# A change to a kernel

A Trainium2 kernel in raw Bass. Each change is traced through the code before it is run; then its result is given, and at the end why.

## The inputs

From the reference program:

~~~python
D_MODEL = 2048
BATCH = 1
SEQ = 128
DEPTH = 1
DEC_BATCH = 1
DEC_SEQ = 512
PAST_LEN = 128
GRID_W = 64
NA_HEADS = 8
NA_HEAD_DIM = 64
NA_WIDTH = NA_HEADS * NA_HEAD_DIM
NA_WIN_ROWS = 8
NA_WIN_COLS = 16
SG_GROUPS = 4
SG_GROUP_DIM = 128
SG_WIDTH = SG_GROUPS * SG_GROUP_DIM
SG_CHUNK = 128
RW_HEADS = 16
RW_HEAD_DIM = 64
RW_WIDTH = RW_HEADS * RW_HEAD_DIM
DECAY_LORA = 64
AAA_LORA = 64
GATE_LORA = 128
N_EXPERTS = 16
D_EXPERT = 1024
CAPACITY_FACTOR = 2
N_MOD = 6
NORM_EPS = 1e-6
GN_EPS = 64e-5
IN_COLS = 3 * NA_WIDTH + 2 * SG_WIDTH + 3 * RW_WIDTH + DECAY_LORA + AAA_LORA + GATE_LORA
kernel_name = 'hybrid_diffusion_natten_sgu_rwkv7_ec_step'
_drawn_inputs = setup_inputs
def setup_inputs(seed: int = 0) -> dict:
    key = jax.random.key(seed)
    ks = iter(jax.random.split(key, 40))
    L, D = DEPTH, D_MODEL
    def nrm(shape, scale):
        return scale * jax.random.normal(next(ks), shape, jnp.float32)
    return {
        'x_prompt': nrm((BATCH, SEQ, D), 1.0),
        'x_sample': nrm((DEC_BATCH, DEC_SEQ, D), 1.0),
        'cache_k': nrm((DEC_BATCH, L, PAST_LEN, NA_HEADS, NA_HEAD_DIM), 1.0),
        'cache_v': nrm((DEC_BATCH, L, PAST_LEN, NA_HEADS, NA_HEAD_DIM), 1.0),
        'state_wkv': nrm((DEC_BATCH, L, 2, RW_HEADS, RW_HEAD_DIM, RW_HEAD_DIM), 1.0),
        'c': nrm((DEC_BATCH, D), 1.0),
        'c_ctx': nrm((D,), 1.0),
        'w_ada': nrm((L, D, N_MOD * D), 0.5 * D ** -0.5),
        'b_ada': nrm((L, N_MOD * D), 0.02),
        'g_pre_mix': 1.0 + nrm((L, D), 0.02),
        'g_post_mix': 1.0 + nrm((L, D), 0.02),
        'g_pre_ffn': 1.0 + nrm((L, D), 0.02),
        'g_post_ffn': 1.0 + nrm((L, D), 0.02),
        'w_in': nrm((L, D, IN_COLS), D ** -0.5),
        'na_rpb': nrm((L, NA_HEADS, 2 * NA_WIN_ROWS - 1, 2 * NA_WIN_COLS - 1), 0.1),
        'sg_gain': 1.0 + nrm((L, SG_WIDTH), 0.02),
        'sg_w': nrm((L, SG_GROUPS, SG_CHUNK, SG_CHUNK), SG_CHUNK ** -0.5),
        'sg_b': 1.0 + nrm((L, SG_GROUPS, SG_CHUNK), 0.02),
        'rw_w0': jax.random.uniform(next(ks), (L, 2, RW_WIDTH), jnp.float32, -5.0, 0.0),
        'rw_w2': nrm((L, 2, DECAY_LORA, RW_WIDTH), 0.1 * DECAY_LORA ** -0.5),
        'rw_a0': nrm((L, 2, RW_WIDTH), 0.1),
        'rw_a2': nrm((L, 2, AAA_LORA, RW_WIDTH), 0.5 * AAA_LORA ** -0.5),
        'rw_g2': nrm((L, GATE_LORA, RW_WIDTH), GATE_LORA ** -0.5),
        'rw_kk': 0.85 + nrm((L, RW_WIDTH), 0.02),
        'rw_ka': 1.0 + nrm((L, RW_WIDTH), 0.02),
        'rw_rk': nrm((L, RW_HEADS, RW_HEAD_DIM), 0.1),
        'rw_ln_w': 1.0 + nrm((L, RW_WIDTH), 0.02),
        'rw_ln_b': nrm((L, RW_WIDTH), 0.02),
        'w_out': nrm((L, D, D), D ** -0.5),
        'w_router': nrm((L, D, N_EXPERTS), D ** -0.5),
        'w_gate': nrm((L, N_EXPERTS, D, D_EXPERT), D ** -0.5),
        'w_up': nrm((L, N_EXPERTS, D, D_EXPERT), D ** -0.5),
        'w_down': nrm((L, N_EXPERTS, D_EXPERT, D), D_EXPERT ** -0.5),
    }
def setup_inputs(seed=0):
    import zlib
    import numpy as np
    out = dict(_drawn_inputs(seed))
    spreads = {}
    factors = {'g_post_mix': 2.748,
     'g_post_ffn': 8.0,
     'na_rpb': 4.195,
     'sg_gain': 4.995,
     'sg_b': 3.567,
     'rw_w2': 6.546,
     'rw_kk': 3.505,
     'rw_ln_w': 4.347,
     'rw_ln_b': 8.0}
    for name, (base, spread) in spreads.items():
        noise = np.random.default_rng([zlib.crc32(name.encode()), seed]).standard_normal(out[name].shape)
        drawn = base * np.exp(spread * noise) if base else spread * noise
        out[name] = __import__('jax').numpy.asarray(drawn.astype(out[name].dtype))
    for name, factor in factors.items():
        out[name] = (out[name] * factor).astype(out[name].dtype)
    return out
~~~

## The kernel

This version passes the check below. Parts that the changes do not touch are left out, as marked.

~~~python
from contextlib import ExitStack
import numpy as np
import concourse.bass as bass
from concourse import mybir
F32 = mybir.dt.float32
ALU = mybir.AluOpType
ACT = mybir.ActivationFunctionType
AX_X = mybir.AxisListType.X
P = 128
D = 2048
KD = D // P
TP, TS = 128, 512
T = TP + TS
NT = T // P
GRID_W, NAH, DH = 64, 8, 64
# ... lines 16 to 19 left out
CK = 64
NCK = T // CK
NCP = TP // CK
NE, DE = 16, 1024
# ... lines 24 to 29 left out
NR = 2 * (TS // GRID_W) - 1
ZQ, ZK, ZU, ZR, ZKC, ZV, ZX = 0, 4, 8, 12, 20, 28, 36
# ... lines 32 to 34 left out
        self.eng, self.sem, self.n = eng, sem, 0
# ... lines 36 to 39 left out
def dram_ap(ap, offset, dims):
    return bass.AP(tensor=ap.tensor, offset=ap.offset + offset, ap=[list(d) for d in dims])
def bcast_rows(ap, offset, n, rows=P):
    return dram_ap(ap, offset, [[0, rows], [1, n]])
def block_modulation(nc, c, c_ctx, w_ada, b_ada, g_pre, vectors, rpb, x_prompt, x_sample, w_in, ident_d, par_d,
                     ident, cond_t, table, hT, gsc, shift, ring_in, w_got):
    NB, TILES = 8, 4
    GC = NB * 512
    RING = 4
    NV = sum(v_rows for _, v_rows in vectors)
    NR_ALL = NV + 3 * KD
    WB = 256
    X_AFTER = [0, 3, 6, 9, 12]
    X_TURN = [2, 5, 8, 11, 14]
    with ExitStack() as ctx:
        def sb(name, shape):
            return ctx.enter_context(nc.sbuf_tensor(name, shape, F32))
        def sem(name):
            return nc.alloc_semaphore(name)
        cond = sb("ada_cond", [2 * KD, P])
        cond_s = sb("ada_cond_silu", [2 * KD, P])
        cond_w = sb("ada_cond_w", [P, KD, 32])
        ring = sb("ada_ring", [P, RING, GC])
        rows = sb("ada_rows", [P, 2, 512])
# ... lines 64 to 68 left out
        acc = ctx.enter_context(nc.psum_tensor("ada_acc", [P, NB // TILES, 512], F32))
        turn = ctx.enter_context(nc.psum_tensor("ada_turn", [P, 512], F32))
        xps = ctx.enter_context(nc.psum_tensor("ada_xps", [P, 4, 512], F32))
# ... lines 72 to 77 left out
        ss_done, rs_done, turned, h_act, h_dve = (sem("ada_" + n) for n in ("ss", "rs", "xturned", "hact", "hdve"))
# ... lines 79 to 134 left out
        def _(pe):
            pe.wait_ge(silu_done, 1)
            pe.wait_ge(ident_made, 2)
            pe.transpose(turn[:, 0:2 * KD], cond_s[:], ident[0:2 * KD, 0:2 * KD]).then_inc(cond_turned, 1)
            pe.wait_ge(cond_ready, 2)
            pe.wait_ge(vec_in, 16 * (len(vectors) + 2))
            pe.transpose(turn[:, 2 * KD:2 * KD + NR_ALL], vrow[:], ident[0:NR_ALL, 0:NR_ALL]).then_inc(par_turned, 1)
            for k in range(KD):
                pe.wait_ge(w_in_sem[k % RING], 16 * (k // RING + 1))
                for b in range(NB):
                    mm = pe.matmul(acc[32 * (b % TILES):32 * (b % TILES) + 32, b // TILES, :], cond_w[:, k, :],
                                   ring[:, k % RING, b * 512:(b + 1) * 512], start=(k == 0), stop=(k == KD - 1))
                mm.then_inc(k_used, 1)
                if k in X_TURN:
                    t = X_TURN.index(k)
                    pe.wait_ge(rs_done, 3 * t + 3)
                    for q in range(4):
                        if t:
                            pe.wait_ge(h_dve if q % 2 else h_act, 2 * (t - 1) + q // 2 + 1)
                        for j in range(4):
                            kx = 4 * q + j
                            mm = pe.transpose(xps[:, q, j * P:(j + 1) * P], xt[:, t % 2, kx * P:(kx + 1) * P], ident[:])
                        mm.then_inc(turned, 1)
            pe.wait_ge(h_act, 2 * NT)
            pe.wait_ge(h_dve, 2 * NT)
            for part in range(2):
                pe.wait_ge(row_act if part else row_dve, 1)
                for q in range(4):
                    mm = pe.transpose(xps[:, part, q * P:(q + 1) * P], rows[:, part, q * P:(q + 1) * P], ident[:])
                mm.then_inc(mod_turned, 1)
        @block.vector
        def _(dve):
            link = Chain(dve, dchain).link
            dve.wait_ge(cond_turned, 1)
            nc.vector.tensor_copy(cond_t[:].rearrange("p c k -> p (c k)"), turn[:, 0:2 * KD]).then_inc(cond_ready, 1)
# ... lines 170 to 175 left out
            link(nc.vector.scalar_tensor_tensor(gain1[:], par[:, NV + KD:NV + 2 * KD], 1.0, gain, ALU.add, ALU.mult))
            for t in range(NT):
                dve.wait_ge(ss_done, 2 * t + 1)
                nc.vector.tensor_scalar(rstd[:, t:t + 1], ssq[:, t:t + 1], 1.0 / D, NORM_EPS, ALU.mult, ALU.add).then_inc(rs_done, 1)
                dve.wait_ge(ss_done, 2 * t + 2)
                nc.vector.reciprocal(rstd[:, t:t + 1], rr[:, t:t + 1]).then_inc(rs_done, 1)
                dve.wait_ge(rs_done, 3 * t + 2)
                nc.vector.tensor_scalar(xt[:, t % 2, :], xt[:, t % 2, :], rstd[:, t:t + 1], None, ALU.mult).then_inc(rs_done, 1)
                for q in (1, 3):
                    dve.wait_ge(turned, 4 * t + q + 1)
                    nc.vector.tensor_copy(hT[:, 4 * q:4 * q + 4, t * P:(t + 1) * P],
                                          xps[:, q, :].rearrange("p (k n) -> p k n", n=P)).then_inc(h_dve, 1)
            dve.wait_ge(k_used, KD)
            nc.vector.tensor_copy(rows[:, 0, :], acc[:, 0, :]).then_inc(row_dve, 1)
            def by_cond(part):
                return xps[:, part, :].rearrange("p (q j r) -> p r j q", q=4, j=TILES)[:, 0:2]
            def columns(v):
                return v.rearrange("p (j q) -> p j q", q=4).unsqueeze(1).to_broadcast([P, 2, TILES, 4])
            def whole(v):
                return v.rearrange("p c (j q) -> p c j q", q=4)
            dve.wait_ge(mod_turned, 1)
            link(nc.vector.tensor_tensor(whole(shift[:]), by_cond(0), columns(par[:, NV:NV + KD]), ALU.add))
# ... lines 198 to 392 stand in the diff
        def sb(name, shape):
            return ctx.enter_context(nc.sbuf_tensor(name, shape, F32))
        def sem(name):
            return nc.alloc_semaphore(name)
        ident = sb("gk_ident", [P, P])
        vs = sb("gk_vs", [P, NT, SGG, P])
        sq = sb("gk_sq", [P, NT, SGG, P])
        gain = sb("gk_gain", [P, SGG, P])
        ws = sb("gk_ws", [P, SGG, P])
        wst = sb("gk_wst", [P, SGG, P])
        brow = sb("gk_brow", [1, SGG, P])
        ones = sb("gk_ones", [1, P])
        ss, sr, rs = sb("gk_ss", [P, NT * SGG]), sb("gk_sr", [P, NT * SGG]), sb("gk_rs", [P, NT * SGG])
        eps = sb("gk_eps", [P, 2])
        ut = sb("gk_ut", [P, SGG, T])
# ... lines 408 to 411 left out
        k2 = sb("gk_k2", [P, PB, T])
        nrm = sb("gk_nrm", [P, NPAIR, T])
        ps = ctx.enter_context(nc.psum_tensor("gk_ps", [P, 8, 512], F32))
        par_in, k_in = sem("gk_parin"), (sem("gk_kin0"), sem("gk_kin1"))
        small_in, vs_in, ut_in = sem("gk_small"), sem("gk_vsin"), sem("gk_utin")
        made, made_eps = sem("gk_made"), sem("gk_mdeps")
# ... lines 418 to 423 left out
        def _(sp):
            sp.dma_start(par[:], par_d).then_inc(par_in, 16)
            for p in range(0, NPAIR, PB):
                sp.dma_start(kt[:, p:p + PB, :], z_d[ZKC + p:ZKC + p + PB].rearrange("g p t -> p g t")).then_inc(k_in[p // PB], 16)
            sp.dma_start(vs[:].rearrange("p t g c -> p t (g c)"), vs_d.rearrange("t p c -> p t c")).then_inc(vs_in, 16)
            sp.dma_start(ident[:], ident_d).then_inc(small_in, 16)
# ... lines 430 to 432 left out
            sp.dma_start(ut[:], z_d[ZU:ZU + SGG].rearrange("g p t -> p g t")).then_inc(ut_in, 16)
# ... lines 434 to 440 left out
        def _(pool):
            nc.gpsimd.memset(ones[:], 1.0)
            nc.gpsimd.memset(eps[:, 0:1], NORM_EPS)
            nc.gpsimd.memset(eps[:, 1:2], 1e-12).then_inc(made, 1)
        @block.tensor
        def _(pe):
            pe.wait_ge(made, 2)
            def sums(p0):
                for p in range(p0, p0 + PB):
# ... lines 450 to 454 left out
                    pe.matmul(ps[:, b + 1, 0:T - 512], blk[:], k2[:, p % PB, 512:T], start=True, stop=True).then_inc(sumd, 1)
# ... lines 456 to 459 left out
            for g in range(SGG):
                tr = pe.transpose(ps[:, 0, g * P:(g + 1) * P], ws[:, g, :], ident[:])
# ... lines 462 to 464 left out
            for g in range(SGG):
                if g >= 4:
                    pe.wait_ge(gated, 2 * (g - 3))
                for t in range(NT):
                    dst = ps[:, 4 + g, 0:P] if t == 0 else ps[:, g, (t - 1) * P:t * P]
                    pe.matmul(dst, vs[:, t, g, :], wst[:, g, :], start=True, stop=False)
                    mm = pe.matmul(dst, ones[:], brow[:, g, :], start=False, stop=True)
# ... lines 472 to 474 left out
        def _(act):
            act.wait_ge(made, 2)
            def flat(p):
# ... lines 478 to 529 left out
def block_attention(nc, z_d, v_d, cache_k, cache_v, ident_d, bias_d, o_d, new_k, new_v):
    GR = TS // GRID_W
    QS = DH ** -0.5
    NP, NB = NAH // 2, 8
    TILES = [1, 2, 3, 4, 0]
    PAIRS = [(p, t) for p in range(NP) for t in TILES]
    NPAIRS = len(PAIRS)
    HEADS = (slice(0, DH), slice(DH, P))
    BIASED = [(p, t, hh) for p, t in PAIRS for hh in range(2) if t]
    with ExitStack() as ctx:
        def sb(name, shape):
            return ctx.enter_context(nc.sbuf_tensor("at_" + name, shape, F32))
        def sem(name):
            return nc.alloc_semaphore("at_" + name)
        ident, colmask, none = sb("ident", [P, P]), sb("colmask", [P, GRID_W]), sb("none", [P, TP])
# ... lines 545 to 553 left out
        ps_o = ctx.enter_context(nc.psum_tensor("at_ps_o", [P, 2, 512], F32))
        once, made, bias_ready, q_ready, pre_turned, kct_ready = (sem(n) for n in ("once", "made", "biasrdy", "qready", "preturned", "kctr"))
# ... lines 556 to 578 left out
            def load_bias(n):
                p, t, hh = BIASED[n]
                if n >= NB:
                    sp.wait_ge(maxed, unit_of(n - NB) + 1)
                for r2 in range(2):
                    row = (2 * p + hh) * NR + (GR - 1) - 2 * (t - 1) - r2
                    sp.dma_start(bias[r2 * GRID_W:(r2 + 1) * GRID_W, n % NB, 0:TS].rearrange("c (r k) -> c r k", k=GRID_W),
                                 toep[row:row + GR].rearrange("r c k -> c r k")).then_inc(bias_in[n % NB], 16)
# ... lines 587 to 798 left out
    ORDER = [list(range(NCK)), list(range(NCP))[::-1] + list(range(NCP, NCK))[::-1]]
# ... lines 800 to 813 left out
    index = {j: n for n, j in enumerate(plan)}
# ... lines 815 to 827 left out
        def sb(name, shape):
            return ctx.enter_context(nc.sbuf_tensor("rw_" + name, shape, F32))
        def sem(name):
            return nc.alloc_semaphore("rw_" + name)
# ... lines 832 to 858 left out
        once_in, loads, loads_free, made = sem("once"), sem("loads"), sem("loadsfree"), sem("made")
# ... lines 860 to 876 left out
            def load(p):
                for dst, row in ((rt, ZR), (kt, ZKC), (vt, ZV)):
                    sp.dma_start(dst[:], z_d[bass.ds(row + p, 1)].rearrange("o p t -> p (o t)")).then_inc(loads, 16)
                sp.dma_start(kk[:], kk_d[bass.ds(p, 1)].rearrange("o p t -> p (o t)")).then_inc(loads, 16)
                for d in range(2):
                    sp.dma_start(wa2[0:64, d, :], w2[0, d, :, bass.ds(p * P, P)]).then_inc(loads, 16)
                    sp.dma_start(wa2[64:P, d, :], a2[0, d, :, bass.ds(p * P, P)]).then_inc(loads, 16)
                    sp.dma_start(sin[:, d, :], state[d, bass.ds(2 * p, 2)].rearrange("o v k -> (o v) k")).then_inc(loads, 16)
            def store(p):
                for d in range(2):
                    sp.wait_ge(w_ev, (2 * p + d) * NCK + NCP + 1)
                    sp.dma_start(state_out[d, bass.ds(2 * p, 2)].rearrange("o v k -> (o v) k"), fo[:, d, :]).then_inc(fo_out, 16)
                sp.wait_ge(osum_done, p + 2)
                sp.dma_start(o_raw_d[bass.ds(p, 1)].rearrange("o p t -> p (o t)"), osum[:]).then_inc(o_out, 16)
# ... lines 891 to 1256 left out
    slabs, slot = KD - res, n % len(ring_in)
# ... lines 1258 to 1263 left out
        def sb(name, shape):
            return ctx.enter_context(nc.sbuf_tensor("ro_" + name, shape, F32))
        def sem(name):
            return nc.alloc_semaphore("ro_" + name)
# ... lines 1268 to 1271 left out
        ps = [ctx.enter_context(nc.psum_tensor(f"ro_{n}", [P, 1024], F32)) for n in ("mean", "var", "bonus", "gate")]
        once, made, sx_done, ch = sem("once"), sem("made"), sem("sx"), sem("ch")
        loads = (sem("load0"), sem("load1"))
        meaned, centred, squared, vard, rsd, rk_done, bonused, done, out = (sem(n) for n in
            ("meaned", "centred", "squared", "vard", "rsd", "rk", "bonused", "done", "out"))
# ... lines 1277 to 1359 left out
        def sb(name, shape):
            return ctx.enter_context(nc.sbuf_tensor("om_" + name, shape, F32))
        def sem(name):
            return nc.alloc_semaphore("om_" + name)
        ident, wr, eps = sb("ident", [P, P]), sb("wr", [P, KD, NE]), sb("eps", [P, 1])
# ... lines 1365 to 1372 left out
        ps = ctx.enter_context(nc.psum_tensor("om_ps", [P, 8, 512], F32))
        once, made, o_in, w_used = sem("once"), sem("made"), sem("oin"), sem("used")
# ... lines 1375 to 1530 left out
def load_expert(sp, weights, ring, slot_in, e, r, n, used=None):
    w_gate, w_up, w_down = weights
    slot = n % len(slot_in)
# ... lines 1534 to 1536 left out
        src = w[0, e, (r // 2) * 256:(r // 2 + 1) * 256, :].rearrange("o (p k) f -> p (o k) f", p=P)
        dst = ring[:, slot, :].rearrange("p (k f) -> p k f", k=2)
    else:
        src = w_down[0, e, (r - 16) * P:(r - 15) * P, :].rearrange("o p f -> p (o f)")
        dst = ring[:, slot, :]
# ... lines 1542 to 1547 left out
        def sb(name, shape, dt=F32):
            return ctx.enter_context(nc.sbuf_tensor("se_" + name, shape, dt))
        wk = sb("wk", [NE, T])
        top, at = sb("top", [NE, ROWS]), sb("at", [NE, ROWS], mybir.dt.uint32)
        row = sb("row", [NE, ROWS])
        zero = sb("zero", [P, D])
        ps = ctx.enter_context(nc.psum_tensor("se_ps", [P, 512], F32))
        once, found, turned, done, zeroed, out = (nc.alloc_semaphore("se_" + n) for n in ("once", "found", "turned", "done", "zeroed", "out"))
# ... lines 1556 to 1590 left out
def block_experts(nc, tok, gate, h2_d, ident, weights, ring, slot_in, ffn_d):
    RING = len(slot_in)
    GU, DN = 16, 8
    PER = GU + DN
    M = CAPS + CAPP
    GROUPS = (slice(0, 32), slice(32, 64), slice(64, M))
    with ExitStack() as ctx:
        def sb(name, shape):
            return ctx.enter_context(nc.sbuf_tensor("ex_" + name, shape, F32))
        def sem(name):
            return nc.alloc_semaphore("ex_" + name)
# ... lines 1602 to 1605 left out
        ps = ctx.enter_context(nc.psum_tensor("ex_ps", [P, 8, 512], F32))
# ... lines 1607 to 1649 left out
        def _(pe):
# ... lines 1651 to 1688 left out
            def down(e, n0, it, between=None):
# ... lines 1690 to 1694 left out
                for k in range(8):
                    slot_ready(n0 + k, it)
                    w = ring[:, (n0 + k) % RING]
                    for c in range(3):
# ... lines 1699 to 1701 left out
                        mm = pe.matmul(ps[96:96 + rows.stop - rows.start, 3 + c, :], hidt[:, k, rows], w[:, 3 * 512:4 * 512], start=(k == 0), stop=(k == 7))
# ... lines 1703 to 1719 left out
            base = GU + (NE - 2) * PER
# ... lines 1721 to 1727 left out
        def _(act):
# ... lines 1729 to 1765 left out
            base = GU + (NE - 2) * PER
# ... lines 1767 to 1771 left out
        def _(dve):
# ... lines 1773 to 1805 left out
            base = GU + (NE - 2) * PER
# ... lines 1807 to 1810 left out
def block_final(nc, x1_d, ffn_d, mod_d, g_post_ffn, y_prompt, y_sample):
    with ExitStack() as ctx:
        def sb(name, shape):
            return ctx.enter_context(nc.sbuf_tensor("fi_" + name, shape, F32))
        def sem(name):
            return nc.alloc_semaphore("fi_" + name)
        g2, gp = sb("g2", [P, 2, D]), sb("gp", [P, D])
        x, f, junk, st, eps = sb("x", [P, NT, D]), sb("f", [P, NT, D]), sb("junk", [P, D]), sb("st", [P, NT, 3]), sb("eps", [P, 1])
        once, made, ss, done, out = (sem(n) for n in ("once", "made", "ss", "done", "out"))
        loads = [sem(f"load{t}") for t in range(NT)]
        block = ctx.enter_context(nc.Block())
        @block.sync
        def _(sp):
# ... lines 1824 to 1826 left out
            for t in range(NT):
                sp.wait_ge(done, t + 1)
                sp.dma_start(y_prompt[0] if t == 0 else y_sample[0, (t - 1) * P:t * P, :], x[:, t, :]).then_inc(out, 16)
            sp.wait_ge(out, 16 * NT)
        @block.gpsimd
        def _(pool):
            pool.dma_start(gp[:], bcast_rows(g_post_ffn, 0, D)).then_inc(once, 16)
            for cnd in range(2):
                pool.dma_start(g2[:, cnd, :], bcast_rows(mod_d, cnd * 6 * D + 5 * D, D)).then_inc(once, 16)
        @block.scalar
        def _(act):
            act.wait_ge(made, 1)
            for t in range(NT):
# ... lines 1840 to 1842 left out
                nc.scalar.activation(st[:, t, 1:2], st[:, t, 0:1], ACT.Sqrt, scale=1.0 / D, bias=eps[:]).then_inc(ss, 1)
        @block.vector
        def _(dve):
            link = Chain(dve, nc.alloc_semaphore("fi_ch")).link
            nc.vector.memset(eps[:], NORM_EPS).then_inc(made, 1)
            dve.wait_ge(once, 48)
            for cnd in range(2):
                last = nc.vector.tensor_tensor(g2[:, cnd, :], g2[:, cnd, :], gp[:], ALU.mult)
            link(last)
            for t in range(NT):
# ... lines 1853 to 1855 left out
                nc.vector.tensor_tensor(x[:, t, :], x[:, t, :], f[:, t, :], ALU.add).then_inc(done, 1)
def trunk(nc, a, s):
    with nc.cleanup_on_exit():
        trunk_mixers(nc, a, s)
    trunk_experts(nc, a, s)
def trunk_mixers(nc, a, s):
    def channel_rows(ap):
        if ap.shape[-1] == DH:
            return ap.rearrange("a (k two) d -> (a k) (two d)", two=2)
        return ap.rearrange("a (k p) -> (a k) p" if len(ap.shape) == 2 else "a b (k p) -> (a b k) p", p=P)
    vectors = [(channel_rows(a[n]), NPAIR * (2 if n in ("rw_w0", "rw_a0") else 1))
               for n in ("rw_kk", "rw_ka", "rw_rk", "rw_ln_w", "rw_ln_b", "rw_w0", "rw_a0")]
    with ExitStack() as ctx:
        def sb(name, shape):
            return ctx.enter_context(nc.sbuf_tensor("head_" + name, shape, F32))
        ident, cond_t, table = sb("ident", [P, P]), sb("cond_t", [P, 2, KD]), sb("table", [NAH * NR, W2])
        hT, gsc, shift, ring_in = sb("hT", [P, KD, T]), sb("gsc", [P, 2, KD]), sb("shift", [P, 2, KD]), sb("ring_in", [P, 2, KD, 256])
# ... lines 1873 to 1879 stand in the diff
    block_attention(nc, s["z"], s["v"], a["cache_k"].rearrange(flat), a["cache_v"].rearrange(flat), s["ident"],
                    s["bias"], s["o"], a["new_cache_k"].rearrange(flat), a["new_cache_v"].rearrange(flat))
    states = "a b d h v k -> (a b d) h v k"
    block_rwkv(nc, s["z"], s["kk"], s["par"], a["rw_w2"], a["rw_a2"], a["state_wkv"].rearrange(states), s["ident"],
               s["o_raw"], a["new_state_wkv"].rearrange(states))
def trunk_experts(nc, a, s):
    with ExitStack() as ctx:
        w_res = ctx.enter_context(nc.sbuf_tensor("w_out_res", [P, 3, D], F32))
        w_ring = ctx.enter_context(nc.sbuf_tensor("w_out_ring", [P, 6, D], F32))
        res_in, ring_in = nc.alloc_semaphore("w_out_res_in"), [nc.alloc_semaphore(f"w_out_ring_in{i}") for i in range(6)]
        block_rwkv_output(nc, s["z"], s["o_raw"], s["par"], a["rw_g2"], a["w_out"], w_res, w_ring, res_in, ring_in, s["o"])
        block_output_and_middle(nc, s["o"], a["w_out"], w_res, w_ring, res_in, ring_in, s["mod"], a["g_post_mix"], a["g_pre_ffn"],
                                a["x_prompt"], a["x_sample"], a["w_router"], s["ident"], s["x1"], s["h2"], s["afft"])
    with ExitStack() as ctx:
        ring = ctx.enter_context(nc.sbuf_tensor("experts_ring", [P, 12, 2048], F32))
        tok = ctx.enter_context(nc.sbuf_tensor("experts_tok", [CAPS + CAPP, NE], mybir.dt.uint32))
        gate = ctx.enter_context(nc.sbuf_tensor("experts_gate", [CAPS + CAPP, NE], F32))
        ident = ctx.enter_context(nc.sbuf_tensor("experts_ident", [P, P], F32))
        slot_in = [nc.alloc_semaphore(f"experts_slot{i}") for i in range(12)]
        weights = (a["w_gate"], a["w_up"], a["w_down"])
        block_select(nc, s["afft"], s["ident"], ident, weights, ring, slot_in, tok, gate, s["ffn"])
        block_experts(nc, tok, gate, s["h2"], ident, weights, ring, slot_in, s["ffn"])
# ... lines 1902 to 1919 left out
    for name, shape in _OUTS:
# ... lines 1921 to 1925 left out
~~~

## The check

Each version is built for the chip and then run in the instruction-level simulator with its race detector on. The run must end, and the outputs must be finite and agree with the reference within bounds. A version can fail by a data race, a semaphore race, a deadlock, NaN or inf, wrong values, a read of memory that it has not written, or a refusal by the build. The simulator fills memory that was never written with NaN and refuses most reads of bytes that still belong to an earlier tile. The race detector takes semaphore waits and drains, with what follows from them, as order. Queue order serves between TensorE's matmuls and transposes, except in the row-tile case below; on another engine it does not order a compute instruction's write after an earlier compute instruction's read, whatever the distance. It also counts as data races, when nothing orders them, two engines on one PSUM bank and 32-partition quadrant, reads included; two matmuls from different row tiles of one tiling mode into one bank and quadrant; and two Pool instructions in which different Q7 cores both read or both write the same 16 partitions, the cores being counted from each operand's start partition. A wait on an engine's compute instruction covers its earlier compute instructions. Most reads of SBUF or PSUM bytes last written under another tensor's name are refused, padding included.

## Change 1, to the kernel above

~~~diff
--- before.py
+++ after.py
@@ -198,195 +198,305 @@
             dve.wait_ge(mod_turned, 2)
             link(nc.vector.tensor_tensor(whole(gsc[:]), by_cond(1), columns(gain), ALU.mult))
             link(nc.vector.tensor_tensor(whole(gsc[:]), whole(gsc[:]), columns(gain1[:]), ALU.add))
-def block_projection(nc, w_in, w_ada, b_ada, cond, table, hT, gsc, shift, ring, w_got, bias_d, mod_d, z_d, v_d, vs_d):
-    MC, MG0 = 1024, 3
+def block_projection(nc, w_in, w_ada, b_ada, cond, table, ident, hT, gsc, shift, ring, w_got, bias_d, mod_d, z_d, v_d, vs_d):
+    MC = 1024
     NMG = 4 * D // MC
-    MR = 4
+    MR = 2
+    PER = 12
     WB = 256
     NBLK = NCOL // WB
-    KINDS = "zzvzs" + "z" * 7
-    H0 = 5
-    ZROW = [ZQ, ZK, None, ZU, None]
+    KH, TH = KD // 2, T // 2
+    NST = 3
+    SPECIAL = {4: (v_d, 0), 5: (v_d, 1), 8: (vs_d, 0), 9: (vs_d, 1)}
+    SPEC = sorted(SPECIAL)
+    ZROW = {0: ZQ, 1: ZQ + 2, 2: ZK, 3: ZK + 2, 6: ZU, 7: ZU + 2}
+    ZROW.update({b: ZR + 2 * (b - 10) for b in range(10, NBLK)})
+    SEQ = []
+    for b in range(NBLK):
+        SEQ.append((b, "cols"))
+        if b - 1 in SPECIAL:
+            SEQ.append((b - 1, "rows"))
+    SEQ_OF = {what: i for i, what in enumerate(SEQ)}
+    def stored(i):
+        return SEQ[i][1] == "rows" or SEQ[i][0] not in SPECIAL
+    def stores_by(i):
+        return sum(stored(j) for j in range(i % NST, i + 1, NST))
+    def group_end(g):
+        return (32 * g + 31) // PER
+    ORDER = ("p1", "p6", "p7", "p5", "p2", "p4", "p3")
+    USES = []
+    for b in range(NBLK):
+        USES.append(("p1", b))
+        if b - 1 in SPECIAL:
+            USES.extend((f"rows{n}", b - 1) for n in range(3))
+        USES.extend(("sum", g) for g in range(NMG) if group_end(g) + 1 == b)
+        USES.extend((name, b) for name in ORDER[1:])
+    USE_OF = {what: i for i, what in enumerate(USES)}
     with ExitStack() as ctx:
         def sb(name, shape):
-            return ctx.enter_context(nc.sbuf_tensor(name, shape, F32))
+            return ctx.enter_context(nc.sbuf_tensor("pj_" + name, shape, F32))
         def sem(name):
-            return nc.alloc_semaphore(name)
-        stage = sb("pj_stage", [P, 4, 768])
-        m_ring = sb("pj_mring", [P, MR, 2, MC])
-        m_acc = sb("pj_macc", [P, NMG, 2, MC])
-        pick = sb("pj_pick", [P, 2, 32])
-        m_rows = sb("pj_mrows", [P, 4, 512])
+            return nc.alloc_semaphore("pj_" + name)
+        t1, t2, t4 = (sb(n, [P, KH, TH]) for n in ("t1", "t2", "t4"))
+        s1, s2, s4 = (sb(n, [P, 2, KH, P]) for n in ("s1", "s2", "s4"))
+        stage = sb("stage", [P, NST, 2, T])
+        m_ring = sb("mring", [P, MR, 2, MC])
+        m_acc = sb("macc", [P, 2, 2, MC])
+        ones = sb("ones", [P, 32])
+        m_rows = sb("mrows", [P, 2, 512])
         ps = ctx.enter_context(nc.psum_tensor("pj_ps", [P, 8, 512], F32))
-        h_act, h_dve, table_out = sem("pj_hact"), sem("pj_hdve"), sem("pj_tabout")
-        col_done, ev_act, ev_dve = sem("pj_col"), sem("pj_evact"), sem("pj_evdve")
-        out_sem = [sem(f"pj_out{i}") for i in range(4)]
-        m_got = [sem(f"pj_mgot{i}") for i in range(MR)]
-        mac, m_bias, picked, m_summed, m_added, m_out = (sem("pj_" + n) for n in ("mac", "mbias", "picked", "msum", "madded", "mout"))
+        h_act, h_dve, t_ready, sums_pool, sums = (sem(n) for n in ("hact", "hdve", "tready", "sumspool", "sums"))
+        prod, p1c, c11, u2, u3, u4, c22, c21, c12 = (sem(n) for n in ("prod", "p1c", "c11", "u2", "u3", "u4", "c22", "c21", "c12"))
+        rows_turned, rows_done, table_out = sem("rowsturned"), sem("rowsdone"), sem("tabout")
+        out_sem = [sem(f"out{i}") for i in range(NST)]
+        m_got = [sem(f"mgot{i}") for i in range(MR)]
+        mac, made, m_summed, m_added = (sem(n) for n in ("mac", "made", "msum", "madded"))
+        m_bias, m_out = (sem("mbias0"), sem("mbias1")), (sem("mout0"), sem("mout1"))
         block = ctx.enter_context(nc.Block())
-        def w_cols(b):
-            return w_in[0, :, bass.ds(b * WB, WB)].rearrange("(k p) n -> p k n", p=P)
-        def group_of(h):
-            return h - MG0 if not isinstance(h, int) or MG0 <= h < MG0 + NMG else None
-        def m_cols(ap, j, row_stride):
-            return dram_ap(ap, 2 * D + 512 * j, [[row_stride, 2], [D, 4], [1, 512]])
-        def over_blocks(eng, body, first=0):
-            for h in range(first, H0):
-                for half in range(2):
-                    body(h, half, KINDS[h])
-            with eng.Fori(H0, NBLK // 2) as h:
-                for half in range(2):
-                    body(h, half, "z")
-            body(NBLK // 2, 0, "z")
+        def a_part(b, i, j):
+            return ring[:, b % 2, j * KH:(j + 1) * KH, i * P:(i + 1) * P]
+        def b_part(i, j):
+            return hT[:, i * KH:(i + 1) * KH, j * TH:(j + 1) * TH]
+        def c_part(b, i, j):
+            return stage[:, SEQ_OF[(b, "cols")] % NST, i, j * TH:(j + 1) * TH]
+        def bank(name, n):
+            return ps[:, USE_OF[(name, n)] % 8, :]
+        def m_row(ap, g, j, row_stride):
+            return dram_ap(ap, 2 * D + MC * g + 512 * (j // 2) + row_stride * (j % 2), [[0, 1], [1, 512]])
         @block.sync
         def _(sp):
-            sp.wait_ge(picked, 1)
-            for j in range(4):
-                sp.dma_start(m_rows[32 * j:32 * j + 2], m_cols(b_ada, j, 0)).then_inc(m_bias, 16)
-            def load(h, half, kind):
-                sp.wait_ge(col_done, 4 * h + 2 * half - 2)
-                sp.dma_start(ring[:, half, :, :], w_cols(2 * h + half)).then_inc(w_got[half], 16)
-                g = group_of(h)
-                if g is not None:
-                    for i in range(4 * half, 4 * half + 4):
-                        if not isinstance(g, int) or 8 * g + i >= MR:
-                            sp.wait_ge(mac, 4 * (8 * g + i - MR + 1))
-                        src = w_ada[0, 2 * i * P:(2 * i + 2) * P, bass.ds(2 * D + g * MC, MC)].rearrange("(k p) n -> p k n", p=P)
-                        sp.dma_start(m_ring[:, i % MR], src).then_inc(m_got[i % MR], 16)
-            over_blocks(sp, load, first=1)
-            sp.wait_ge(m_added, 4)
-            for j in range(4):
-                sp.dma_start(m_cols(mod_d, j, 6 * D), m_rows[32 * j:32 * j + 2]).then_inc(m_out, 16)
-            sp.wait_ge(m_out, 64)
+            def pair(i):
+                if i >= MR:
+                    sp.wait_ge(mac, 4 * (i - MR + 1))
+                g, k2 = i // 8, i % 8
+                src = w_ada[0, 2 * k2 * P:(2 * k2 + 2) * P, 2 * D + g * MC:2 * D + (g + 1) * MC].rearrange("(k p) n -> p k n", p=P)
+                sp.dma_start(m_ring[:, i % MR], src).then_inc(m_got[i % MR], 16)
+            def load_bias(g):
+                if g >= 2:
+                    sp.wait_ge(m_out[g % 2], 64 * (g // 2))
+                for j in range(4):
+                    sp.dma_start(m_rows[32 * j:32 * j + 1, g % 2, :], m_row(b_ada, g, j, 0)).then_inc(m_bias[g % 2], 16)
+            def store_mod(g):
+                sp.wait_ge(m_added, g + 1)
+                for j in range(4):
+                    sp.dma_start(m_row(mod_d, g, j, 6 * D), m_rows[32 * j:32 * j + 1, g % 2, :]).then_inc(m_out[g % 2], 16)
+            sp.wait_ge(made, 2)
+            for b in range(NBLK):
+                if 2 <= b + 1 < NBLK:
+                    sp.wait_ge(prod, 7 * b)
+                    sp.dma_start(ring[:, (b + 1) % 2], w_in[0, :, (b + 1) * WB:(b + 2) * WB].rearrange("(k p) n -> p k n", p=P)).then_inc(w_got[(b + 1) % 2], 16)
+                for g in range(NMG):
+                    if group_end(g) + 2 == b:
+                        store_mod(g)
+                for i in range(PER // 4 * b, min(PER // 4 * (b + 1), 8 * NMG)):
+                    pair(i)
+                    if i % 8 == 0:
+                        load_bias(i // 8)
+            for g in range(NMG):
+                if group_end(g) + 2 >= NBLK:
+                    store_mod(g)
+            for s in range(2):
+                sp.wait_ge(m_out[s], 64 * NMG // 2)
         @block.gpsimd
         def _(pool):
-            def store(h, half, kind):
-                for j in range(2):
-                    slot, n = 2 * half + j, 4 * h + 2 * half + j
-                    pool.wait_ge(ev_act, n + 1)
-                    pool.wait_ge(ev_dve, n + 1)
-                    if kind == "z":
-                        row = ZROW[h] if isinstance(h, int) and h < H0 else ZR + 4 * (h - H0)
-                        pool.dma_start(z_d[bass.ds(row + 2 * half + j, 1)].rearrange("o p n -> p (o n)"),
-                                       stage[:, slot, 0:T]).then_inc(out_sem[slot], 16)
-                    else:
-                        dst = v_d if kind == "v" else vs_d
-                        t0, t1 = ((0, 2), (2, 5))[j]
-                        pool.dma_start(dst[t0:t1, :, half * WB:(half + 1) * WB].rearrange("t p c -> p t c"),
-                                       stage[:, slot, 0:WB * (t1 - t0)].rearrange("p (t c) -> p t c", c=WB)).then_inc(out_sem[slot], 16)
+            nc.gpsimd.memset(ones[:], 1.0).then_inc(made, 1)
+            nc.gpsimd.memset(m_rows[:], 0.0).then_inc(made, 1)
+            pool.wait_ge(w_got[0], 16)
+            nc.gpsimd.tensor_tensor(s1[:, 0], a_part(0, 1, 0), a_part(0, 1, 1), ALU.add).then_inc(sums_pool, 1)
+            pool.wait_ge(sums_pool, 1)
+            nc.gpsimd.tensor_tensor(s2[:, 0], s1[:, 0], a_part(0, 0, 0), ALU.subtract).then_inc(sums_pool, 1)
+            nc.gpsimd.tensor_tensor(a_part(0, 1, 0), a_part(0, 0, 0), a_part(0, 1, 0), ALU.subtract).then_inc(sums_pool, 1)
+            pool.wait_ge(sums_pool, 2)
+            nc.gpsimd.tensor_tensor(s4[:, 0], a_part(0, 0, 1), s2[:, 0], ALU.subtract).then_inc(sums_pool, 1)
             def expand(i):
                 r = i * NR
                 pool.dma_start(bias_d[r:r + NR].rearrange("r (c w) -> r c w", w=W2),
                                table[r:r + NR, :].unsqueeze(1).to_broadcast([NR, GRID_W, W2])).then_inc(table_out, 16)
-            def store_expand(h, half, kind):
-                store(h, half, kind)
-                if isinstance(h, int) and 2 * h + half < NAH:
-                    expand(2 * h + half)
-            over_blocks(pool, store_expand)
+            for i, (b, kind) in enumerate(SEQ):
+                slot = i % NST
+                if kind == "rows":
+                    pool.wait_ge(rows_done, SPEC.index(b) + 1)
+                    dst, half = SPECIAL[b]
+                    pool.dma_start(dst[:, :, half * WB:(half + 1) * WB].rearrange("t p c -> p t c"),
+                                   stage[:, slot].rearrange("p a t -> p (a t)").rearrange("p (t c) -> p t c", c=WB)).then_inc(out_sem[slot], 16)
+                elif b not in SPECIAL:
+                    pool.wait_ge(c11, b + 1)
+                    pool.wait_ge(c12, b + 1)
+                    pool.dma_start(z_d[ZROW[b]:ZROW[b] + 2].rearrange("g p t -> p g t"), stage[:, slot]).then_inc(out_sem[slot], 16)
+                if kind == "cols" and b < NAH:
+                    expand(b)
             pool.wait_ge(table_out, 16 * NAH)
-            for s in range(4):
-                pool.wait_ge(out_sem[s], 16 * len([n for n in range(2 * NBLK) if n % 4 == s]))
+            for s in range(NST):
+                pool.wait_ge(out_sem[s], 16 * sum(stored(i) for i in range(s, len(SEQ), NST)))
         @block.scalar
         def _(act):
             for k in range(0, KD, 2):
                 nc.scalar.activation(hT[:, k, TP:T], hT[:, k, TP:T], ACT.Identity, scale=gsc[:, 1, k:k + 1], bias=shift[:, 1, k:k + 1])
                 nc.scalar.activation(hT[:, k, 0:TP], hT[:, k, 0:TP], ACT.Identity, scale=gsc[:, 0, k:k + 1],
                                      bias=shift[:, 0, k:k + 1]).then_inc(h_act, 1)
-            def evacuate(h, half, kind):
-                for j in range(2):
-                    n, slot, base = 4 * h + 2 * half + j, 2 * half + j, 4 * half
-                    act.wait_ge(col_done, n + 1)
-                    if not isinstance(h, int) or h:
-                        act.wait_ge(out_sem[slot], 16 * h)
-                    if kind == "z":
-                        a = nc.scalar.copy(stage[:, slot, TP:T], ps[:, base + 2 * j, :])
-                    elif j == 0:
-                        a = nc.scalar.copy(stage[:, slot, 0:WB], ps[:, base, 0:WB])
+            def slot_free(i):
+                if i >= NST:
+                    if stored(i - NST):
+                        act.wait_ge(out_sem[i % NST], 16 * stores_by(i - NST))
                     else:
-                        a = nc.scalar.copy(stage[:, slot, 0:2 * WB], ps[:, base + 2, :])
-                    a.then_inc(ev_act, 1)
-            over_blocks(act, evacuate)
+                        act.wait_ge(rows_turned, SPEC.index(SEQ[i - NST][0]) + 1)
+            for b in range(NBLK):
+                slot_free(SEQ_OF[(b, "cols")])
+                act.wait_ge(prod, 7 * b + 1)
+                nc.scalar.copy(c_part(b, 0, 0), bank("p1", b)[:, 0:TH]).then_inc(p1c, 1)
+                if b - 1 in SPECIAL:
+                    i = SEQ_OF[(b - 1, "rows")]
+                    slot_free(i)
+                    act.wait_ge(rows_turned, SPEC.index(b - 1) + 1)
+                    flat = stage[:, i % NST].rearrange("p a t -> p (a t)")
+                    for n in range(3):
+                        width = min(2 * WB, NT * WB - 2 * n * WB)
+                        a = nc.scalar.copy(flat[:, 2 * n * WB:2 * n * WB + width], bank(f"rows{n}", b - 1)[:, 0:width])
+                    a.then_inc(rows_done, 1)
         @block.vector
         def _(dve):
-            nc.vector.memset(m_rows[:], 0.0)
-            nc.vector.memset(pick[:, 0, 0:1], 1.0)
-            nc.vector.memset(pick[:, 0, 1:32], 0.0)
-            nc.vector.memset(pick[:, 1, 0:1], 0.0)
-            nc.vector.memset(pick[:, 1, 1:2], 1.0)
-            nc.vector.memset(pick[:, 1, 2:32], 0.0).then_inc(picked, 1)
             for k in range(1, KD, 2):
                 nc.vector.tensor_scalar(hT[:, k, TP:T], hT[:, k, TP:T], gsc[:, 1, k:k + 1], shift[:, 1, k:k + 1], ALU.mult, ALU.add)
                 nc.vector.tensor_scalar(hT[:, k, 0:TP], hT[:, k, 0:TP], gsc[:, 0, k:k + 1], shift[:, 0, k:k + 1],
                                         ALU.mult, ALU.add).then_inc(h_dve, 1)
-            def evacuate(h, half, kind):
-                for j in range(2):
-                    n, slot, base = 4 * h + 2 * half + j, 2 * half + j, 4 * half
-                    g = group_of(h)
-                    if g is not None:
-                        for k in range(8 * half + 4 * j, 8 * half + 4 * j + 4):
-                            accumulate(g, k)
-                    dve.wait_ge(col_done, n + 1)
-                    if not isinstance(h, int) or h:
-                        dve.wait_ge(out_sem[slot], 16 * h)
-                    if kind == "z":
-                        a = nc.vector.tensor_copy(stage[:, slot, 0:TP], ps[:, base + 2 * j + 1, 0:TP])
-                    elif j == 0:
-                        a = nc.vector.tensor_copy(stage[:, slot, WB:2 * WB], ps[:, base + 1, 0:WB])
-                    else:
-                        a = nc.vector.tensor_copy(stage[:, slot, 2 * WB:3 * WB], ps[:, base + 3, 0:WB])
-                    a.then_inc(ev_dve, 1)
-            def accumulate(g, k):
-                w = m_ring[:, (k // 2) % MR, k % 2, :]
-                for cnd in range(2):
-                    acc = m_acc[:, bass.ds(g, 1), cnd, :].rearrange("p o n -> p (o n)")
-                    scalar = cond[:, cnd * KD + k:cnd * KD + k + 1]
-                    if k % 2 == 0 and cnd == 0:
-                        dve.wait_ge(m_got[(k // 2) % MR], 32 * g + 16 * (k // 8) + 16)
+            dve.wait_ge(h_act, KH)
+            dve.wait_ge(h_dve, KH)
+            nc.vector.tensor_tensor(t1[:], b_part(0, 1), b_part(0, 0), ALU.subtract).then_inc(t_ready, 1)
+            dve.wait_ge(t_ready, 1)
+            nc.vector.tensor_tensor(t2[:], b_part(1, 1), t1[:], ALU.subtract).then_inc(t_ready, 1)
+            nc.vector.tensor_tensor(b_part(0, 1), b_part(1, 1), b_part(0, 1), ALU.subtract).then_inc(t_ready, 1)
+            dve.wait_ge(t_ready, 2)
+            nc.vector.tensor_tensor(t4[:], b_part(1, 0), t2[:], ALU.subtract).then_inc(t_ready, 1)
+            def accumulate(b, n):
+                for q in range(PER * b + 2 * n, PER * b + 2 * n + 2):
+                    if q >= 32 * NMG:
+                        return
+                    g, k, cnd = q // 32, q % 32 // 2, q % 2
+                    i = q // 4
+                    w, acc, scalar = m_ring[:, i % MR, k % 2, :], m_acc[:, g % 2, cnd, :], cond[:, cnd * KD + k:cnd * KD + k + 1]
+                    if q % 4 == 0:
+                        dve.wait_ge(m_got[i % MR], 16 * (i // MR + 1))
                     if k == 0:
+                        if g >= 2 and cnd == 0:
+                            dve.wait_ge(m_summed, g - 1)
                         a = nc.vector.tensor_scalar(acc, w, scalar, None, ALU.mult)
                     else:
-                        dve.wait_ge(mac, 32 * g + 2 * k + cnd - 1)
+                        dve.wait_ge(mac, q - 1)
                         a = nc.vector.scalar_tensor_tensor(acc, w, scalar, acc, ALU.mult, ALU.add)
                     a.then_inc(mac, 1)
-            over_blocks(dve, evacuate)
-            dve.wait_ge(m_bias, 64)
-            for b in range(4):
-                dve.wait_ge(m_summed, b + 1)
-                nc.vector.tensor_tensor(m_rows[:, b, :], ps[:, 4 + b, :], m_rows[:, b, :], ALU.add).then_inc(m_added, 1)
+            def sums_of(b, which):
+                s, base = b % 2, 4 * (b - 1)
+                if which == 0:
+                    dve.wait_ge(w_got[s], 16 * (b // 2 + 1))
+                    dve.wait_ge(prod, 7 * (b - 1))
+                    nc.vector.tensor_tensor(s1[:, s], a_part(b, 1, 0), a_part(b, 1, 1), ALU.add).then_inc(sums, 1)
+                    dve.wait_ge(sums, base + 1)
+                    nc.vector.tensor_tensor(s2[:, s], s1[:, s], a_part(b, 0, 0), ALU.subtract).then_inc(sums, 1)
+                else:
+                    nc.vector.tensor_tensor(a_part(b, 1, 0), a_part(b, 0, 0), a_part(b, 1, 0), ALU.subtract).then_inc(sums, 1)
+                    dve.wait_ge(sums, base + 2)
+                    nc.vector.tensor_tensor(s4[:, s], a_part(b, 0, 1), s2[:, s], ALU.subtract).then_inc(sums, 1)
+            def add(dst, one, name, b, done):
+                nc.vector.tensor_tensor(dst, one, bank(name, b)[:, 0:TH], ALU.add).then_inc(done, 1)
+            for b in range(NBLK):
+                q11, q12, q21, q22 = (c_part(b, i, j) for i in range(2) for j in range(2))
+                accumulate(b, 0)
+                dve.wait_ge(p1c, b + 1)
+                dve.wait_ge(prod, 7 * b + 2)
+                add(q12, q11, "p6", b, u2)
+                accumulate(b, 1)
+                dve.wait_ge(u2, b + 1)
+                dve.wait_ge(prod, 7 * b + 3)
+                add(q21, q12, "p7", b, u3)
+                accumulate(b, 2)
+                for g in range(NMG):
+                    if group_end(g) + 1 == b:
+                        dve.wait_ge(m_summed, g + 1)
+                        dve.wait_ge(m_bias[g % 2], 64 * (g // 2 + 1))
+                        nc.vector.tensor_tensor(m_rows[:, g % 2, :], m_rows[:, g % 2, :], bank("sum", g), ALU.add).then_inc(m_added, 1)
+                dve.wait_ge(u3, b + 1)
+                dve.wait_ge(prod, 7 * b + 4)
+                add(q22, q21, "p5", b, c22)
+                add(q12, q12, "p5", b, u4)
+                if b + 1 < NBLK:
+                    sums_of(b + 1, 0)
+                accumulate(b, 3)
+                dve.wait_ge(prod, 7 * b + 5)
+                add(q11, q11, "p2", b, c11)
+                if b + 1 < NBLK:
+                    sums_of(b + 1, 1)
+                accumulate(b, 4)
+                dve.wait_ge(prod, 7 * b + 6)
+                add(q21, q21, "p4", b, c21)
+                accumulate(b, 5)
+                dve.wait_ge(u4, b + 1)
+                dve.wait_ge(prod, 7 * b + 7)
+                add(q12, q12, "p3", b, c12)
         @block.tensor
         def _(pe):
-            def multiply(h, half, kind):
-                base = 4 * half
-                pe.wait_ge(w_got[half], 16 * (h + 1))
-                if not isinstance(h, int) or h:
-                    pe.wait_ge(ev_act, 4 * h + 2 * half - 2)
-                    pe.wait_ge(ev_dve, 4 * h + 2 * half - 2)
-                for j in range(2):
-                    if kind == "z":
-                        for dst, t0, t1 in ((ps[:, base + 2 * j, :], TP, T), (ps[:, base + 2 * j + 1, 0:TP], 0, TP)):
-                            for k in range(KD):
-                                if isinstance(h, int) and h + half + j == 0 and t1 == T:
-                                    pe.wait_ge(h_dve if k % 2 else h_act, k // 2 + 1)
-                                mm = pe.matmul(dst, ring[:, half, k, j * P:(j + 1) * P], hT[:, k, t0:t1],
-                                               start=(k == 0), stop=(k == KD - 1))
+            def free_bank(name, n):
+                i = USE_OF[(name, n)] - 8
+                if i >= 0:
+                    was, m = USES[i]
+                    readers = {"p1": p1c, "p6": u2, "p7": u3, "p5": u4, "p2": c11, "p4": c21, "p3": c12, "sum": m_added}
+                    if was in readers:
+                        pe.wait_ge(readers[was], m + 1)
                     else:
-                        for t, bank, c0 in (((0, 0, 0), (1, 1, 0)), ((2, 2, 0), (3, 2, WB), (4, 3, 0)))[j]:
-                            for k in range(KD):
-                                mm = pe.matmul(ps[:, base + bank, c0:c0 + WB], hT[:, k, t * P:(t + 1) * P], ring[:, half, k, :],
-                                               start=(k == 0), stop=(k == KD - 1))
-                    mm.then_inc(col_done, 1)
-            over_blocks(pe, multiply)
-            pe.wait_ge(picked, 1)
-            pe.wait_ge(mac, 32 * NMG)
-            pe.wait_ge(ev_act, 2 * (NBLK - 1))
-            pe.wait_ge(ev_dve, 2 * (NBLK - 1))
-            for b in range(4):
-                for cnd in range(2):
-                    for j in range(4):
-                        g, c0 = (4 * b + j) // 2, 512 * (j % 2)
-                        mm = pe.matmul(ps[32 * j:32 * j + 32, 4 + b, :], pick[:, cnd, :], m_acc[:, g, cnd, c0:c0 + 512],
-                                       start=(cnd == 0), stop=(cnd == 1))
+                        pe.wait_ge(rows_done, SPEC.index(m) + 1)
+            def product(name, b, a, h):
+                free_bank(name, b)
+                for k in range(KH):
+                    if b == 0 and name == "p1":
+                        pe.wait_ge(h_dve if k % 2 else h_act, k // 2 + 1)
+                    mm = pe.matmul(bank(name, b)[:, 0:TH], a[:, k, :], h[:, k, :], start=(k == 0), stop=(k == KH - 1))
+                mm.then_inc(prod, 1)
+            def summed(b, i):
+                if b == 0:
+                    pe.wait_ge(sums_pool, i)
+                else:
+                    pe.wait_ge(sums, 4 * (b - 1) + i)
+            def rows_of(b):
+                pe.wait_ge(c11, b + 1)
+                pe.wait_ge(c12, b + 1)
+                for t in range(NT):
+                    if t % 2 == 0:
+                        free_bank(f"rows{t // 2}", b)
+                    for cc in range(2):
+                        c0 = (t % 2) * WB + cc * P
+                        tr = pe.transpose(bank(f"rows{t // 2}", b)[:, c0:c0 + P], stage[:, SEQ_OF[(b, "cols")] % NST, cc, t * P:(t + 1) * P], ident[:])
+                tr.then_inc(rows_turned, 1)
+            def modulation_sums(g):
+                free_bank("sum", g)
+                pe.wait_ge(made, 2)
+                pe.wait_ge(mac, 32 * (g + 1))
+                for j in range(4):
+                    mm = pe.matmul(bank("sum", g)[32 * j:32 * j + 32, :], ones[:], m_acc[:, g % 2, j % 2, 512 * (j // 2):512 * (j // 2) + 512],
+                                   start=True, stop=True)
                 mm.then_inc(m_summed, 1)
+            for b in range(NBLK):
+                s = b % 2
+                pe.wait_ge(w_got[s], 16 * (b // 2 + 1))
+                product("p1", b, a_part(b, 0, 0), b_part(0, 0))
+                if b - 1 in SPECIAL:
+                    rows_of(b - 1)
+                for g in range(NMG):
+                    if group_end(g) + 1 == b:
+                        modulation_sums(g)
+                if b == 0:
+                    pe.wait_ge(t_ready, 2)
+                summed(b, 2)
+                product("p6", b, s2[:, s], t2[:])
+                if b == 0:
+                    pe.wait_ge(t_ready, 3)
+                summed(b, 3)
+                product("p7", b, a_part(b, 1, 0), b_part(0, 1))
+                product("p5", b, s1[:, s], t1[:])
+                product("p2", b, a_part(b, 0, 1), b_part(1, 0))
+                if b == 0:
+                    pe.wait_ge(t_ready, 4)
+                product("p4", b, a_part(b, 1, 1), t4[:])
+                summed(b, 4)
+                product("p3", b, s4[:, s], b_part(1, 1))
 def block_gating_and_keys(nc, z_d, vs_d, sg_gain, sg_w, sg_b, ident_d, par_d, kk_d, o_d):
     PB = 4
     with ExitStack() as ctx:
@@ -1873,7 +1983,7 @@
         w_got = [nc.alloc_semaphore(f"head_w_in{i}") for i in range(2)]
         block_modulation(nc, a["c"], a["c_ctx"], a["w_ada"], a["b_ada"], a["g_pre_mix"], vectors, a["na_rpb"], a["x_prompt"], a["x_sample"],
                          a["w_in"], s["ident"], s["par"], ident, cond_t, table, hT, gsc, shift, ring_in, w_got)
-        block_projection(nc, a["w_in"], a["w_ada"], a["b_ada"], cond_t[:].rearrange("p c k -> p (c k)"), table, hT, gsc, shift, ring_in, w_got,
+        block_projection(nc, a["w_in"], a["w_ada"], a["b_ada"], cond_t[:].rearrange("p c k -> p (c k)"), table, ident, hT, gsc, shift, ring_in, w_got,
                          s["bias"], s["mod"], s["z"], s["v"], s["vs"])
     block_gating_and_keys(nc, s["z"], s["vs"], a["sg_gain"], a["sg_w"], a["sg_b"], s["ident"], s["par"], s["kk"], s["o"])
     flat = "a b c h d -> (a b c) (h d)"
~~~

### Trace

1. Hunks in order.
   - `block_projection` gains `ident`. `MR` goes 4 to 2, and `PER = 12`, `NST = 3`, `SEQ` and `USES` are new.
   - SBUF: `t1,t2,t4`, `s1,s2,s4`, `stage` [P,3,2,640], `m_ring`, `m_acc`, `ones`, `m_rows`. PSUM `ps` stays 8 banks, now taken by `USE_OF % 8`.
   - Semaphores: `prod`, `p1c`, `u2..u4`, `c11..c12`, `sums`, `sums_pool`, `t_ready`, `rows_turned`, `rows_done`, `made` and others.
   - SP: static loads of w_in, w_ada pairs, bias and mod stores.
   - Pool: memsets, sums for block 0, stores.
   - ACT: P1 copies and row copies.
   - DVE: T terms, S terms, accumulation, and seven adds per block.
   - PE: seven half-size products, transposes, modulation sums.
   - The caller passes `ident`.

2. Is the algebra right? S1=A21+A22, S2=S1-A11, S3=A11-A21, S4=A12-S2; T1=B12-B11, T2=B22-T1, T3=B22-B12, and t4=B21-T2, the negated T4. The adds give q12=P1+P6, q21=q12+P7, q22=q21+P5, q12+=P5, q11+=P2, q21+=P4 (sign folded into t4) and q12+=P3. That is Winograd's form, so the values hold up to fp32 rounding.

3. Space. The new tiles take 30720+24576+15360+16384+16384+128+4096 = 107648 bytes. The head holds about 74.6 KB plus a small table. That is well under 208 KiB.

4. Ring reuse. SP at trip b waits `prod, 7 * b`, which means every product of block b-1, and then loads block b+1 into that slot. The last product p3 waits on `summed(b, 4)`, so the S-term readers are covered too. Trip b=1 loads block 2; b=21 loads block 22; b=22 loads none. `sums_of(b)` writes slot b%2 after `prod >= 7*(b-1)`, so the products of b-2 are finished. In place, `a_part(b,1,0)` is written after `sums >= base+1`, which covers the read by S1. Pool does the same for block 0 with `sums_pool >= 1`. On `hT`, T3 overwrites `b_part(0,1)` after `t_ready >= 1`. PE waits 2, 3 and 4 on `t_ready` before T2, T3 and t4.

5. Modulation. `group_end` is 2,5,7,10,13,15,18,21, sums run in blocks 3,6,8,11,14,16,19,22, and stores come one trip later, the last after the loop. Bias loads fall at b=0,2,5,8,10,13,16,18, each after the store of group g-2 (4,7,9,12,15,17). Pair i waits `mac >= 4*(i-1)`, so slot i%2 is free. For i=3b+2 this is 12b+4, reached in `accumulate(b, 1)`, so there is no cycle. An accumulate waits `mac, q - 1`, so its producer q-2 is done. `m_acc` reuse waits `m_summed, g - 1`. The four sums write different quadrants of a bank with full K, and `m_rows` was memset and waited through `made`. Rows off 32*j stay finite and are not stored.

6. Stage slots. SEQ index 4 is (4,cols), 5 (5,cols), 6 (4,rows), 7 (6,cols), 8 (5,rows). Index 7 reuses slot 1, and ACT waits `rows_turned >= 1`. Index 6 reuses slot 0 and waits 32 on `out_sem[0]`, from stores 0 and 3. Index 10 waits 32 on `out_sem[1]` (1 and 7). Index 8 waits `rows_turned >= 2`, after PE read 5's columns. DVE writes follow `p1c`, hence ACT's slot wait. `rows_of` waits `c12`, the last DVE add of the block, so a transpose spanning both T halves sees everything. Row copies of 512, 512 and 256 columns fill 1280 exactly.

7. Banks. `free_bank` looks eight uses back. Block 1: p6 is use 8, bank 0, and waits `p1c >= 1`. Block 6 has 11 uses; p2 takes p1(6)'s bank (p1c 7), while p4 and p3 take the row banks (`rows_done >= 2`), which ACT produces without needing p4. P5 has two readers, and `u4` is the later of them. No bank conflict appears.

8. Now the DVE's own reuse of `stage` inside a block. Is each overwrite of a quarter ordered after its earlier readers?
   - q12: read by the q21 add; rewritten by the `u4` add after `dve.wait_ge(u3, b + 1)`. Ordered.
   - q11: read by the first add; rewritten for `c11` after `u2 >= b+1`. Ordered.
   - q21: read by `add(q22, q21, "p5", b, c22)`; rewritten by `add(q21, q21, "p4", b, c21)`. Nothing anywhere waits on `c22`, and `dve.wait_ge(u4, b + 1)` stands only after the rewrite. Something else must carry it.

9. Middle trip, b=10. Between the two adds `sums_of(11, 0)` runs: S1 increments `sums` to 41, and `dve.wait_ge(sums, base + 1)` waits for it. S1 was issued after the c22 add, and a wait on an engine's compute instruction covers its earlier compute instructions. So q21 is safe there, and likewise for b=0..21.

10. Last trip, b=22. `if b + 1 < NBLK` is false, so both `sums_of` calls disappear. `accumulate(22, 3)` and `accumulate(22, 4)` start at q=270 and 272, above 256, and return without a wait. The remaining waits are `prod >= 159` and `prod >= 160`. Could PE carry c22 in those?
    - Block 22's uses are p1,sum,p6,p7,p5,p2,p4,p3; block 21's are p1,p6,p7,p5,p2,p4,p3.
    - Eight before p2(22) is p2(21), waiting `c11 >= 22`; eight before p4(22) is p4(21), waiting `c21 >= 22`. Both are satisfied in block 21.
    - P4's operands, `a_part` and `t4`, need no new DVE work.

    PE therefore never waits for the c22 or u4 adds of block 22. ACT and SP feed no wait here either; the sum's `m_added` comes before c22.

11. The read of q21 by the c22 add and the write of q21 by the c21 add are thus unordered in block 22, with two adds and only PE waits between. The check says queue order outside TensorE does not order a write after an earlier read, whatever the distance. The Trainium skill page on VectorE also refuses to treat the per-op DRAIN as a fence for same-engine data. This pair exists on every schedule, in stage slot 26%3=2, partitions 0..127, columns 0..319 of the second row group.

12. Weighing. Counters, banks, algebra and loops close, so neither deadlock nor wrong values is expected. The one open place is the last block's overwrite of q21, whose covering wait from step 9 is conditional on a following block. The forecast is a data race reported on `stage` in block 22.

Verdict before the run: it fails with a data race (chance of passing: 7 in 100).

### Result

The version passed the check. It also gave the right result on a Trainium2 chip.

## Why change 1 passed

A near version failed with a semaphore race:

~~~text
SemaphoreRace: DVE (I-1160) waits for semaphore $154 pj_mbias >= 64, which can be met by SP (I-522) (incremented it to 16), SP (I-523) (incremented it to 32), SP (I-524) (incremented it to 48), SP (I-525) (incremented it to 64) and also by SP (I-545) (incremented it to 80), SP (I-546) (incremented it to 96), SP (I-547) (incremented it to 112), SP (I-548) (incremented it to 128): on hardware the wait may pass after either.
~~~

From that version to this one:

~~~diff
--- before.py
+++ after.py
@@ -251,5 +251,6 @@
         out_sem = [sem(f"out{i}") for i in range(NST)]
         m_got = [sem(f"mgot{i}") for i in range(MR)]
-        mac, m_bias, made, m_summed, m_added, m_out = (sem(n) for n in ("mac", "mbias", "made", "msum", "madded", "mout"))
+        mac, made, m_summed, m_added = (sem(n) for n in ("mac", "made", "msum", "madded"))
+        m_bias, m_out = (sem("mbias0"), sem("mbias1")), (sem("mout0"), sem("mout1"))
         block = ctx.enter_context(nc.Block())
         def a_part(b, i, j):
@@ -273,11 +274,11 @@
             def load_bias(g):
                 if g >= 2:
-                    sp.wait_ge(m_out, 64 * (g - 1))
+                    sp.wait_ge(m_out[g % 2], 64 * (g // 2))
                 for j in range(4):
-                    sp.dma_start(m_rows[32 * j:32 * j + 1, g % 2, :], m_row(b_ada, g, j, 0)).then_inc(m_bias, 16)
+                    sp.dma_start(m_rows[32 * j:32 * j + 1, g % 2, :], m_row(b_ada, g, j, 0)).then_inc(m_bias[g % 2], 16)
             def store_mod(g):
                 sp.wait_ge(m_added, g + 1)
                 for j in range(4):
-                    sp.dma_start(m_row(mod_d, g, j, 6 * D), m_rows[32 * j:32 * j + 1, g % 2, :]).then_inc(m_out, 16)
+                    sp.dma_start(m_row(mod_d, g, j, 6 * D), m_rows[32 * j:32 * j + 1, g % 2, :]).then_inc(m_out[g % 2], 16)
             sp.wait_ge(made, 2)
             for b in range(NBLK):
@@ -295,5 +296,6 @@
                 if group_end(g) + 2 >= NBLK:
                     store_mod(g)
-            sp.wait_ge(m_out, 64 * NMG)
+            for s in range(2):
+                sp.wait_ge(m_out[s], 64 * NMG // 2)
         @block.gpsimd
         def _(pool):
@@ -411,5 +413,5 @@
                     if group_end(g) + 1 == b:
                         dve.wait_ge(m_summed, g + 1)
-                        dve.wait_ge(m_bias, 64 * (g + 1))
+                        dve.wait_ge(m_bias[g % 2], 64 * (g // 2 + 1))
                         nc.vector.tensor_tensor(m_rows[:, g % 2, :], m_rows[:, g % 2, :], bank("sum", g), ALU.add).then_inc(m_added, 1)
                 dve.wait_ge(u3, b + 1)
~~~

The place the near version shows to be fragile is the bias count. There `load_bias(0)` and `load_bias(1)` raised one `m_bias`. The second runs at SP trip 2 with no `m_out` wait, while DVE first waits at trip 3. The message shows it: `pj_mbias >= 64` could be met by I-522 to I-525 or with I-545 to I-548, likely groups 0 and 1. The Trainium skill's DMA page gives the rule: two DMAs in flight need separate semaphores when a wait is to count only one of them, since early completions of one fill the other's count.

Here group g raises `m_bias[g % 2]`. Its next user on that semaphore, g+2, first passes `sp.wait_ge(m_out[g % 2], 64 * (g // 2))`. Those stores follow `m_added`, so DVE has already passed the bias wait of group g. Each parity ends at 4 × 64 = 256, which matches the final wait.

The `q21` overwrite in block 22 has no printed wait covering the `c22` read, yet the detector accepted it. By the check's stated wording it should be reported; the printed code does not explain the acceptance. On the chip, the VectorE page has the next op start only when the pipe is empty, except where not held, and the one reported chip run was right. That run does not prove order on every schedule.

The trace in hindsight. Steps 8 to 12 made the forecast. Their counts recheck: in block 22 `sums_of` is gone, `accumulate` returns at q=270 and 272, and PE's bank waits reach only block 21. What failed is the verdict drawn from the pair of step 11, that it would be reported: no report came. It also cited a VectorE warning measured for read-after-write. This pair is a write after a read, and the same page says the next op waits for an empty pipe unless it is not held, which was not weighed. The passing version still has this unwaited pair.

Step 5 checked `m_rows` reuse and load trips but never asked which increments can meet `dve.wait_ge(m_bias[g % 2], 64 * (g // 2 + 1))`. Listing loads 0 and 1 before DVE's trip 3 would have shown why parity matters, and that it closes. The space sum, bank and slot counts of steps 3, 6 and 7 stand.

To carry over. When a double-buffered DMA load runs ahead of its consumer, check that each buffer has its own semaphore, or that the later load is ordered after the earlier load's increments, and that reuse waits for the previous consumer. Do not carry a read-after-write warning over to a write after a read on VectorE without support.
